# A change to a kernel

A Trainium2 kernel in raw Bass for eight cores. Each change is traced through the code before it is run; then its result is given, and at the end why.

## The inputs

From the reference program:

~~~python
D_MODEL = 2048
BATCH = 4
SEQ = 2048
DEPTH = 1
DEC_BATCH = 8
DEC_SEQ = 8
PAST_LEN = 16384
PAGE_SIZE = 128
N_HEADS_A = 8
HEAD_DIM = 128
D_ATTN = N_HEADS_A * HEAD_DIM
D_CONV = D_MODEL - D_ATTN
CONV_WIDTH = 31
DILATED_PATTERNS = ((128, 1), (512, 4), (2048, 16))
MAX_WINDOW = max(w for w, _ in DILATED_PATTERNS)
BAND_BLOCK = 128
D_FF = 4 * D_MODEL
D_IN = 3 * D_ATTN + 2 * D_CONV
LN_EPS = 1e-5
DN_ALPHA = (2 * DEPTH) ** 0.25
DN_BETA = (8 * DEPTH) ** -0.25
ATTN_SCALE = HEAD_DIM ** -0.5
kernel_name = 'hymba_dilated_attn_conformer_conv_decode_step'
def setup_inputs(seed: int = 0) -> dict:
    key = jax.random.key(seed)
    ks = jax.random.split(key, 18)
    n_buf = min(MAX_WINDOW, PAST_LEN)
    nrm = lambda k, shape, scale: jax.random.normal(k, shape, jnp.float32) * scale
    return {
        'x_prompt': nrm(ks[0], (BATCH, SEQ, D_MODEL), 1.0),
        'x_sample': nrm(ks[1], (DEC_BATCH, DEC_SEQ, D_MODEL), 1.0),
        'cache_k': nrm(ks[2], (DEPTH, DEC_BATCH, n_buf, N_HEADS_A, HEAD_DIM), 1.0),
        'cache_v': nrm(ks[3], (DEPTH, DEC_BATCH, n_buf, N_HEADS_A, HEAD_DIM), 1.0),
        'state_conv': nrm(ks[4], (DEPTH, DEC_BATCH, CONV_WIDTH - 1, D_CONV), 0.5),
        'w_in': nrm(ks[5], (DEPTH, D_MODEL, D_IN), D_MODEL ** -0.5),
        'w_dw': nrm(ks[6], (DEPTH, CONV_WIDTH, D_CONV), CONV_WIDTH ** -0.5),
        'b_dw': nrm(ks[7], (DEPTH, D_CONV), 0.02),
        'ln_conv_g': 1.0 + nrm(ks[8], (DEPTH, D_CONV), 0.02),
        'ln_conv_b': nrm(ks[9], (DEPTH, D_CONV), 0.02),
        'w_out': nrm(ks[10], (DEPTH, D_ATTN + D_CONV, D_MODEL), (D_ATTN + D_CONV) ** -0.5 * DN_BETA),
        'ln1_g': 1.0 + nrm(ks[11], (DEPTH, D_MODEL), 0.02),
        'ln1_b': nrm(ks[12], (DEPTH, D_MODEL), 0.02),
        'w_up': nrm(ks[13], (DEPTH, D_MODEL, D_FF), D_MODEL ** -0.5),
        'w_down': nrm(ks[14], (DEPTH, D_FF, D_MODEL), D_FF ** -0.5 * DN_BETA),
        'ln2_g': 1.0 + nrm(ks[15], (DEPTH, D_MODEL), 0.02),
        'ln2_b': nrm(ks[16], (DEPTH, D_MODEL), 0.02),
    }
~~~

## The kernel

This version passes the check below. Parts that the changes do not touch are left out, as marked.

~~~python
import numpy as np
import concourse.bass as bass
import concourse.mybir as mybir
from concourse.bass_utils import run_bass_kernel_spmd
F32 = mybir.dt.float32
BF16 = mybir.dt.bfloat16
AF = mybir.ActivationFunctionType
ALU = mybir.AluOpType
D = 2048
NP = 1024
NS = 8
NT = NP + NS
DIN = 5120
DFF = 8192
ALPHA = float(2.0 ** 0.25)
# ... lines 16 to 37 left out
    def up(self, name, *event, by=1):
        self.count[name] = self.count.get(name, 0) + by
        self.table[(name,) + event] = self.count[name]
        return self.sem(name), by
    def up16(self, name, *event):
        return self.up(name, *event, by=16)
    def at(self, name, *event):
        return 1 if self.known is None else self.known[(name,) + event]
# ... lines 46 to 48 left out
    def wait_ge(self, name, *event):
        value = self.marks.at(name, *event)
        if self.seen.get(name, 0) < value:
            self.seen[name] = value
            self.h.wait_ge(self.marks.sem(name), value)
def conv_order():
    order = [(0, j) for j in range(7)]
# ... lines 56 to 64 left out
def att_order():
# ... lines 66 to 69 left out
    steps, later, wo = [], [], 0
    for n in range(len(items) + 3):
# ... lines 72 to 96 left out
            wo += 1
        while later and later[0][0] <= n:
# ... lines 99 to 105 stand in the diff
PRODUCT = {"M2": ("X2", "B11"), "M4": ("A22", "TC"), "M1": ("X1", "TA"), "M5": ("X5", "B22"), "M3": ("A11", "TB"),
           "M7": ("X7", "TE"), "M6": ("X6", "TD")}
TEMPS = ("C21", "C22", "C11", "C12")
def weight_order():
    order = [("up0", 0, p) for p in range(4)] + [("U", 1, 0)] + [("D", 0, i) for i in range(4)]
    for b in range(1, 7):
# ... lines 112 to 114 left out
        order += [("D", b, i) for i in range(4)]
    return order + [("up7", 7, p) for p in range(4)] + [("dn7", 7, i) for i in range(4)]
# ... lines 117 to 122 stand in the diff
        ks = (2 * k2, 2 * k2 + 1)
        out += [("sub", t, k) for k in ks] + [("mul", t, k) for k in ks]
        out += [("hT", t, c) for k in ks for c in range(4 * k, 4 * k + 4)]
    return out
def back_order():
# ... lines 128 to 164 stand in the diff
            else:
                steps += [[("hsum", "TD"), ("hsum", "TE")], [("hsum", "TA")], [("hsum", "TC")], [], [],
# ... lines 167 to 171 left out
        kind, b, p = WORDER[s]
# ... lines 173 to 235 left out
    return steps
# ... lines 237 to 247 stand in the diff
            bank[s] = (2 * (u % 4), 2)
# ... lines 249 to 253 left out
def front_banks():
    order = [("gl", ch, ti, x) for ch in range(1, 8) for ti in range(3) for x in "ag"]
# ... lines 256 to 262 left out
    bank = {g: (6 + i) % 8 for i, g in enumerate(order)}
# ... lines 264 to 279 left out
def _build(nc, M):
    def din(name, shape):
# ... lines 282 to 288 stand in the diff
    woutP_d = din("woutP", [16, 128, 2048])
    wupP_d = din("wupP", [32, 128, 4096])
# ... lines 291 to 307 left out
    ks_d = dout("ks", [2040, 1024])
# ... lines 309 to 315 stand in the diff
    cur = [base]
    def region(nbytes):
        o = cur[0]
        cur[0] += (nbytes + 31) // 32 * 32
# ... lines 320 to 333 stand in the diff
        t = at(name, so[0], shape, dt)
        so[0] += (nbytes + 31) // 32 * 32
# ... lines 336 to 347 left out
    so[0] = SM + 7200
# ... lines 349 to 357 stand in the diff
    u_ext = at("u_ext", CV + 18784, [128, 8, 1092], BF16)
    cacc = at("cacc", CV, [128, 8, CE], F32)
# ... lines 360 to 364 left out
    KT = at("KT", KTO, [128, 8, 2048], BF16)
    VN = at("VN", VNO, [128, 16, 1024], BF16)
    vst = [at("vst%d" % i, SL + 16384 + i * 1024, [128, 256], F32) for i in range(4)]
# ... lines 368 to 375 stand in the diff
    EP = [at("EP%d" % i, TMP + i * 1024, [128, 512], BF16) for i in range(6)]
# ... lines 377 to 401 stand in the diff
    ATT = att_order()
# ... lines 403 to 405 left out
        if kind in ("S", "sS", "sO", "sT"):
            S_BANK[(kind, key[0])] = len(S_BANK) % 4
    N_OF = {tuple(s[2:]): s[1] for s in ATT if s[0] == "S"}
    def ps(bank, n, p=128):
        return banks[bank][:p, :n]
# ... lines 411 to 506 left out
    def sp_front(sp):
        sp.h.dma_start(out=pch, in_=pch_d).then_inc(*M.up16("pch", 0))
        sp.h.dma_start(out=lnT, in_=lnT_d).then_inc(*M.up16("lnT", 0))
        sp.wait_ge("u", 7, 2)
        sp.h.dma_start(out=convT_d, in_=u32).then_inc(*M.up16("convT", "last"))
# ... lines 512 to 521 left out
        for hp in range(4):
            for tt in range(8, 17):
# ... lines 524 to 531 left out
                if tt == 15:
                    sp.h.dma_start(out=vscr_v[:, :, hp * 256:hp * 256 + 256], in_=VN[:, :, hp * 256:hp * 256 + 256]) \
                        .then_inc(*M.up16("vscr%d" % hp, 0))
        for vi in range(4):
            M.up("vst%d" % vi, "last", by=0)
    def v16_load(sp, hp):
# ... lines 538 to 541 left out
            sp.wait_ge("att", "pv", N_OF[(2 * hp - 3, 1, 5)])
# ... lines 543 to 550 stand in the diff
        for kind, *key in ATT:
# ... lines 552 to 556 left out
    def pe_front(pe):
        held = {}
        def take(bank):
            if bank in held:
                pe.wait_ge(*held[bank])
        def group(out, pairs, event):
            n = len(pairs)
            for i, (l, r) in enumerate(pairs):
                mm = pe.h.matmul(out, l, r, start=(i == 0), stop=(i == n - 1))
            mm.then_inc(*M.up("pj", *event))
        for c in range(16):
            for j in range(2):
                pe.wait_ge("half%d%d" % (j, c // 8), 0)
                pe.wait_ge("xo%d" % (c // 2), 0)
                for ti, (t0, n) in enumerate(XT3):
                    mm = pe.h.matmul(ps(3 * j + ti, n), slots[:, j, c, :], xo[:, c, t0:t0 + n],
# ... lines 573 to 638 left out
        def take(bank):
            if bank in held:
                pe.wait_ge(*held[bank])
# ... lines 642 to 755 left out
        act.h.mul(out=lnA, in_=lnT[:, 0:2, :], mul=ALPHA).then_inc(*M.up("lnA", 0))
# ... lines 757 to 782 left out
        act.h.copy(out=u6c, in_=u_ext[:, 6, :]).then_inc(*M.up("u6c", 0))
# ... lines 784 to 800 left out
        order = [(q, ch) for q in range(3) for ch in range(8)]
# ... lines 802 to 812 left out
                        act.h.mul(out=S1[:, c0:c0 + cn], in_=ps(FB[("st", q, 0)], cn), mul=1.0 / 1024.0) \
# ... lines 814 to 943 left out
        for q, (t0, n) in enumerate(CT3):
# ... lines 945 to 952 left out
            dve.h.scalar_tensor_tensor(out=Q1[:, t0:t0 + n], in0=ps(FB[("st", q, 1)], n), scalar=1.0 / 1024.0,
                                       in1=csq[i % 2][:, :n], op0=ALU.mult, op1=ALU.subtract) \
                .then_inc(*M.up("cv", q))
        for q, (t0, n) in enumerate(CT3):
# ... lines 957 to 976 left out
    def dve_att(dve):
        for kind, *key in ATT:
# ... lines 979 to 1004 left out
            elif kind == "sO":
# ... lines 1006 to 1014 left out
                dve.h.tensor_scalar(out=ao_s[0:8, (h % 4) * 128:(h % 4 + 1) * 128], in0=o[0:8, 0:128],
# ... lines 1016 to 1022 stand in the diff
    def w_buf(s):
# ... lines 1024 to 1027 left out
        kind, b, p = WORDER[s]
# ... lines 1029 to 1033 left out
    COPY = {"M2": "C22", "M4": "C11", "M5": "C12"}
    FREED = {"M1": "g", "M3": "k3", "M7": "g7", "M6": "k6"}
    U_STEPS = [s for s, w in enumerate(WORDER) if w[0] == "U"]
    def xs(s):
        return U_STEPS.index(s) % 2
# ... lines 1039 to 1053 stand in the diff
        k = 4 * (4 * (b - 1) + p) + TEMPS.index(q) - 5
        if k < 0:
            return "hid", 0, 3, "C22"
# ... lines 1057 to 1069 stand in the diff
            if dc > 1:
                pool.wait_ge("lnQ", x, t, dc - 1)
            pool.h.tensor_tensor(out=Q[:, :n], in0=Q[:, :n], in1=g[:, :n], op=ALU.add) \
                .then_inc(*M.up("lnQ", x, t, dc))
        for kind, *key in BACK:
# ... lines 1075 to 1081 stand in the diff
                    square_sum("L", t, i, ln2[t % 2][1], tmp[SQ2.index((i, t)) % 2], TL[t][1])
            elif kind == "wp":
# ... lines 1084 to 1090 stand in the diff
                    pool.wait_ge(*w_done(N_RING - 5 if s < N_RING + 7 else N_RING - 1))
                stage, b, p = WORDER[s]
                src = (wupP_d if stage in ("up0", "U", "up7") else wdnP_d)[4 * b + p]
                pool.h.dma_start(out=buf, in_=src.rearrange("p (q n) -> p q n", q=4)).then_inc(*M.up16(name, "w", s))
            elif kind == "ws" and key[1] > 0:
                s, x = key
                r, name = w_buf(s)
# ... lines 1098 to 1104 stand in the diff
                        .then_inc(*M.up("wsP", s, 2))
                else:
# ... lines 1107 to 1109 left out
    def sp_back(sp):
        for kind, *key in BACK:
            if kind == "xr":
# ... lines 1113 to 1119 stand in the diff
                sp.wait_ge("bk", "Ux", 6, 3, "M6")
                for i in range(2):
                    sp.wait_ge("hsave%d" % i, 0)
                    sp.h.dma_start(out=(cB[0] if i == 0 else oA[1]).rearrange("p c n -> p (c n)"), in_=hscr_d[i]) \
                        .then_inc(*M.up16("hload%d" % i, 0))
            elif kind == "copy":
                i, b = key
                sp.wait_ge("bk", "dn", b, 3, 2)
# ... lines 1128 to 1138 left out
        sp.wait_ge("copy", "last")
        sp.wait_ge("yout", "last")
    def pe_back(pe, held):
        def take(bank, n=2):
            for b in range(bank, bank + n):
                if b in held:
                    pe.wait_ge(*held[b])
        def hold(bank, n, event):
            for b in range(bank, bank + n):
                held[b] = event
# ... lines 1149 to 1167 stand in the diff
            if w in ("X5", "X2"):
# ... lines 1169 to 1177 left out
        for step in BACK:
            kind, key = step[0], step[1:]
# ... lines 1180 to 1192 stand in the diff
                s, f2 = fc % 4, fc // 4
# ... lines 1194 to 1200 stand in the diff
                hold(b, nb, ("rl0",) + key)
            elif kind == "Ux":
                blk, p, x = key
# ... lines 1204 to 1210 stand in the diff
                wide(b, [(wt[:, c, :], H[h][:, c, :]) for c in range(8)], step)
                hold(b, nb, ("cp", blk, p, x) if x in COPY else ("ud", blk, p, FREED[x]))
            elif kind == "dn":
                blk, dc, t = key
                j, h2 = dc % 8, dc // 8
                s = WSTEP[("D", blk, j // 2)]
                b, nb = BB[step]
# ... lines 1218 to 1222 left out
                for p in range(4):
                    for q in ("C11", "C12", "C21", "C22"):
                        pe.wait_ge("hid", blk, p, q)
                    for f2 in range(2):
                        mm = pe.h.matmul(ps(b, n), w[:, (1, 0, 3, 2)[2 * h2 + f2], j % 2, p, :],
                                         hid[(4 * blk + p) % 5][:, f2, t0:t0 + n], start=(k == 0), stop=(k == 7))
                        k += 1
                mm.then_inc(*M.up("bk", *step))
                hold(b, 1, ("acc",) + step)
            elif kind == "up7":
                fc, t = key
                s, f2 = N_RING + fc % 4, fc // 4
                b, nb = BB[step]
                take(b, nb)
                pe.wait_ge(w_buf(s)[1], "w", s)
# ... lines 1238 to 1246 stand in the diff
                dc = DC7[i]
                s, u, h2 = N_RING + 4 + dc % 8 // 2, dc % 2, dc // 8
                b, nb = BB[step]
                take(b, nb)
# ... lines 1251 to 1259 stand in the diff
                t0, n = TL[t]
                if i == 0:
                    take(6, 1)
                pe.wait_ge("acc", "dn7", i, t)
                mm = pe.h.matmul(ps(6, n), ones2, acc[:, DC7[i], t0:t0 + n], start=(i == 0), stop=(i == 15))
                if i == 15:
                    mm.then_inc(*M.up("bk", "statL", t, 0))
                    hold(6, 1, ("mean", "statL", t))
            elif kind in ("stat", "statL"):
# ... lines 1269 to 1275 stand in the diff
                    b, nb = 6 if i == 0 else BB[step][0] if two_banks else 7, 2 if two_banks else 1
                    take(b, nb)
                    pe.wait_ge("ones2", 0)
                    pe.wait_ge(("lnS", "lnQ")[i], x, t, 15)
                    if two_banks:
                        wide(b, [(ones2, src)], (kind, t, i))
                    else:
                        pe.h.matmul(ps(b, n), ones2, src[:, :n], start=True, stop=True) \
                            .then_inc(*M.up("bk", kind, t, i))
                    hold(b, nb, ("mean" if i == 0 else "var", kind, t))
    def act_back(act):
        for step in BACK:
# ... lines 1288 to 1294 stand in the diff
                else:
# ... lines 1296 to 1310 stand in the diff
                act.wait_ge("lnv", kind, t)
                act.h.activation(out=Q[:, :n], in_=v[:, :n], func=AF.Exp, scale=-0.5).then_inc(*M.up("rs", kind, t))
# ... lines 1313 to 1337 stand in the diff
                g = temp_of(b, p, q)
                act.wait_ge("ud", b, p, {"C21": "a", "C12": "b", "C11": "g7", "C22": "k6"}[q])
                act.h.activation(out=g, in_=g, func=AF.Relu).then_inc(*M.up("rl", *key))
                act.wait_ge("rl", *key)
                if n >= 5:
                    act.wait_ge(*w_done(WSTEP[("D", (n - 5) // 4, 3)]))
                t0 = HALF * (q[2] == "2")
                act.h.activation(out=hid[n % 5][:, int(q[1] == "2"), t0:t0 + HALF], in_=g, func=AF.Square) \
                    .then_inc(*M.up("hid", *key))
# ... lines 1347 to 1356 stand in the diff
                i, t = key
                t0, n = TL[t]
                a, Q = acc[:, DC7[i], t0:t0 + n], ln2[t % 2][1]
                act.wait_ge("acc", *step)
                if i == 0:
                    if t >= 2:
                        act.wait_ge("nrm", "mulL", t - 2, 3)
                    act.h.activation(out=Q[:, :n], in_=a, func=AF.Square).then_inc(*M.up("sqr", "L", t, 0))
# ... lines 1365 to 1369 left out
            elif kind == "y":
# ... lines 1371 to 1373 left out
                act.wait_ge("nrm", "mulL", t, c // 4)
                act.h.activation(out=a, in_=a, func=AF.Identity, scale=lnT[:, 2, c:c + 1],
                                 bias=lnT[:, 3, c:c + 1]).then_inc(*M.up("y", t, c))
    def dve_back(dve):
        acc_last = {}
        def sum_add(x, t, dc, S, first, a, n):
# ... lines 1380 to 1416 stand in the diff
                    dve.wait_ge(*(("acc", "dn7", 15, t) if last else ("acc", "out", t, 15)))
                else:
                    dve.wait_ge("rs", "stat" + last, t)
                    dve.wait_ge("nrm", "sub" + last, t, k)
                dve.h.tensor_tensor(out=a, in0=a, in1=(S if kind[:3] == "sub" else Q)[:, :n].unsqueeze(1)
                                    .to_broadcast([128, 4, n]), op=ALU.subtract if kind[:3] == "sub" else ALU.mult) \
# ... lines 1423 to 1446 stand in the diff
                r, name = w_buf(s)
# ... lines 1448 to 1452 left out
            elif kind == "uc":
                b, p, x = key
                M1, M3, M7, M6 = (two(BB[("Ux", b, p, m)][0]) for m in FREED)
                C21, C22, C11, C12 = (temp_of(b, p, q) for q in TEMPS)
                if x == "a":
                    dve.wait_ge("cp", b, p, "M2")
                    dve.wait_ge("cp", b, p, "M4")
                    dve.wait_ge(*temp_before(b, p, "C21"))
                    ins = dve.h.tensor_tensor(out=C21, in0=C22, in1=C11, op=ALU.add)
                elif x == "g5":
                    dve.wait_ge("cp", b, p, "M5")
                    dve.wait_ge("ud", b, p, "g")
                    ins = dve.h.tensor_tensor(out=C11, in0=C11, in1=C12, op=ALU.subtract)
# ... lines 1466 to 1492 stand in the diff
                t0, n = T3[t]
# ... lines 1494 to 1500 stand in the diff
                elif blk == 1:
                    dve.wait_ge("acc", "dn", 0, dc, t)
                    dve.h.scalar_tensor_tensor(out=a, in0=p, scalar=lnA[:, 1, dc:dc + 1], in1=a, op0=ALU.add,
                                               op1=ALU.add).then_inc(*M.up("acc", *step))
                else:
                    dve.wait_ge("acc", "dn", blk - 1, dc, t)
                    dve.h.tensor_tensor(out=a, in0=p, in1=a, op=ALU.add).then_inc(*M.up("acc", *step))
# ... lines 1508 to 1518 stand in the diff
                    sum_add("L", t, i, ln2[t][0], (("L", t, 0), acc[:, 0, t0:t0 + n]), a, n)
# ... lines 1520 to 1538 left out
        sp = Engine(nc.sync, M)
# ... lines 1540 to 1547 left out
ORDER = np.concatenate([np.arange(512), NP + np.arange(4), 512 + np.arange(512), NP + 4 + np.arange(4)])
def _quadrants(w_up, w_down):
    up = w_up.reshape(2, 8, 128, 8, 2, 4, 128).transpose(3, 5, 2, 4, 0, 1, 6)
    up = np.stack([up[:, :, :, 0, 1], up[:, :, :, 0, 0], up[:, :, :, 1, 1], up[:, :, :, 1, 0]], axis=3)
# ... lines 1552 to 1591 left out
def kernel(x_prompt, x_sample, cache_k, cache_v, state_conv, w_in, w_dw, b_dw, ln_conv_g, ln_conv_b,
# ... lines 1593 to 1602 left out
    lnT = np.ascontiguousarray(np.stack([f(a)[0].reshape(16, 128).T for a in (ln1_g, ln1_b, ln2_g, ln2_b)], axis=1))
# ... lines 1604 to 1609 left out
    for c in range(8):
        b, half = c // 2, c % 2
# ... lines 1612 to 1618 stand in the diff
        in_maps.append(dict(
            xTP=xTP, xc=tile_x(ctx), xo=tile_x(np.concatenate([ctx[NP - 32:], xres], axis=0)),
# ... lines 1621 to 1633 left out
    cp = np.zeros((1, 4, 30, 1024), np.float32)
# ... lines 1635 to 1656 left out
~~~

## The check

Each version is built for the chip and then run in the instruction-level simulator with its race detector on. The run must end, and the outputs must be finite and agree with the reference within bounds. A version can fail by a data race, a semaphore race, a deadlock, NaN or inf, wrong values, a read of memory that it has not written, or a refusal by the build. The simulator fills memory that was never written with NaN and refuses most reads of bytes that still belong to an earlier tile. The race detector takes semaphore waits and drains, with what follows from them, as order. Queue order serves between TensorE's matmuls and transposes, except in the row-tile case below; on another engine it does not order a compute instruction's write after an earlier compute instruction's read, whatever the distance. It also counts as data races, when nothing orders them, two engines on one PSUM bank and 32-partition quadrant, reads included; two matmuls from different row tiles of one tiling mode into one bank and quadrant; and two Pool instructions in which different Q7 cores both read or both write the same 16 partitions, the cores being counted from each operand's start partition. A wait on an engine's compute instruction covers its earlier compute instructions. Most reads of SBUF or PSUM bytes last written under another tensor's name are refused, padding included.

## Change 1, to the kernel above

~~~diff
--- before.py
+++ after.py
@@ -99,7 +99,9 @@
             steps.append(later.pop(0)[1])
     return steps + [x[1] for x in later]
 HALF = 516
-TL = [(0, 516), (516, 264), (780, 144), (924, 108)]
+ROW = 520
+LT = [(0, 516), (516, 344), (860, 172)]
+TL = [(0, 392), (392, 344), (736, 184), (920, 112)]
 SILU_PIECES = [[(0, 354, 0, 0)], [(354, 512, 0, 354), (512, 708, 1, 0)],
                [(708, 1024, 1, 196), (1054, 1058, 0, 512), (1058, 1062, 1, 512)]]
 DC7 = [dc for i in range(4) for dc in (2 * i, 2 * i + 1, 2 * i + 8, 2 * i + 9)]
@@ -117,6 +119,12 @@
 WORDER = weight_order()
 WSTEP = {w: s for s, w in enumerate(WORDER)}
 N_RING = WSTEP[("up7", 7, 0)]
+def xr_order():
+    order = [(0, dc) for dc in range(16)]
+    for st in range(20):
+        order += [(t, dc) for t, dc in ((1, st), (2, st - 4)) if 0 <= dc < 16]
+    return order
+XRL = xr_order()
 def norm_order(t):
     out = []
     for k2 in range(2):
@@ -128,37 +136,42 @@
     steps, todo = [], []
     xr_next = [5]
     def xr_load():
-        if xr_next[0] < 32:
+        if xr_next[0] < len(XRL):
             steps.append(("xr", xr_next[0]))
             xr_next[0] += 1
     def drain(n):
         for _ in range(min(n, len(todo))):
             steps.append(todo.pop(0))
-    for t in range(2):
-        for dc in range(16):
-            steps.append(("out", t, dc))
-            xr_load()
-            if t == 1:
-                if dc in (1, 3, 5):
-                    steps.append(("wp", dc // 2))
-                if dc == 13:
-                    steps.append(("wp", 3))
-                if dc == 0:
-                    steps.append(("stat", 0))
-                    todo += norm_order(0)
-                else:
-                    drain(4)
-    drain(99)
+    for dc in range(16):
+        steps.append(("out", 0, dc))
+        xr_load()
+    for st in range(20):
+        for t, dc in ((1, st), (2, st - 4)):
+            if 0 <= dc < 16:
+                steps.append(("out", t, dc))
+                xr_load()
+                if t == 2 and dc in (1, 3, 5, 13):
+                    steps.append(("wp", (1, 3, 5, 13).index(dc)))
+        if st == 0:
+            steps.append(("stat", 0))
+            todo += norm_order(0)
+        elif st == 17:
+            drain(99)
+            steps.append(("stat", 1))
+            todo += norm_order(1)
+        else:
+            drain(2)
     steps.append(("hsave", 0))
     for t in range(2):
         for i in range(8):
             p, fc = i // 2, i // 2 + 4 * (i % 2)
             steps.append(("up0", fc, t))
             if t == 0:
-                if i == 0:
-                    steps.append(("stat", 1))
-                    todo += norm_order(1)
-                drain(6)
+                if i == 1:
+                    drain(99)
+                    steps.append(("stat", 2))
+                    todo += norm_order(2)
+                drain(4)
                 if i == 7:
                     drain(99)
                     steps.append(("hsave", 1))
@@ -237,11 +250,10 @@
 def back_banks(steps):
     bank, i, j, u = {}, 0, 0, 0
     for s in steps:
-        wide = s[0] in ("out", "up0") or (s[0] in ("up7", "dn7") and s[2] == 0)
-        if wide or s[0] == "stat" or s == ("statL", 0):
+        if s[0] == "up0" or s == ("stat", 0) or s[:2] == ("out", 0):
             bank[s] = (2 * (i % 3), 2)
             i += 1
-        elif s[0] in ("up7", "dn7"):
+        elif s[0] in ("out", "up7", "dn7"):
             bank[s] = (j % 6, 1)
             j += 1
         elif s[0] == "Ux":
@@ -282,7 +294,7 @@
         return nc.dram_tensor(name, list(shape), F32, kind="ExternalInput").ap()
     def dout(name, shape):
         return nc.dram_tensor(name, list(shape), F32, kind="ExternalOutput").ap()
-    xTP_d = din("xTP", [2, 16, 128, HALF])
+    xTP_d = din("xTP", [16, 128, NT])
     xo_d = din("xo", [128, 16, NX])
     xc_d = din("xc", [128, 16, NP])
     winP_d = din("winP", [40, 128, 2048])
@@ -309,7 +321,7 @@
     vs_d = dout("vs", [2048, 1024])
     convs_d = dout("convs", [22, 1024])
     vscr_d = nc.dram_tensor("vscr", [2048, 1024], BF16, kind="Internal").ap()
-    hscr_d = nc.dram_tensor("hscr", [2, 128, 8 * HALF], BF16, kind="Internal").ap()
+    hscr_d = nc.dram_tensor("hscr", [2, 128, 8 * ROW], BF16, kind="Internal").ap()
     vscr_v = vscr_d.rearrange("(j p) n -> p j n", p=128)
     vscr_g = vscr_d.rearrange("(m r) n -> m r n", r=16)
     base = (nc.sbuf_base + 31) // 32 * 32
@@ -320,14 +332,14 @@
         return o
     def at(name, off, shape, dt):
         return nc.alloc_sbuf_tensor_at(name, list(shape), dt, offset=off).ap()
-    XC = region(33024)
+    XC = region(33280)
     XO = region(34048)
     KTO = region(32768)
     VNO = region(32768)
     CV = region(36256)
     SL = region(24576)
     TMP = region(11392)
-    SM = region(8000)
+    SM = region(7744)
     assert cur[0] <= nc.sbuf_top, (cur[0], nc.sbuf_top)
     so = [SM]
     def small(name, shape, dt, nbytes):
@@ -349,9 +361,9 @@
     lnT = small("lnT_s", [128, 4, 16], F32, 256)
     lnA = small("lnA", [128, 2, 16], F32, 128)
     eps_c = small("eps_c", [128, 1], F32, 4)
-    assert so[0] <= SM + 8000, so[0] - SM
-    psum = nc.alloc_psum_tensor("psum", [128, 8, 512], F32).ap()
-    banks = [psum[:, i, :] for i in range(8)]
+    assert so[0] <= SM + 7744, so[0] - SM
+    psum = nc.alloc_psum_tensor("psum", [128, 8 * 512], F32).ap()
+    banks = [psum[:, i * 512:(i + 1) * 512] for i in range(8)]
     slots = at("slots", SL, [128, 6, 16, 128], BF16)
     xo = at("xo_s", XO, [128, 16, NX], BF16)
     xc = at("xc_s", XC, [128, 16, NP], BF16)
@@ -368,8 +380,8 @@
     u6c = at("u6c", SL + 20480, [128, 1092], BF16)
     masks = at("masks", SL + 16448, [128, 7, 512], BF16)
     QT = at("QT", XC, [128, 8, NT], BF16)
-    cB = [at("cB%d" % i, XC + 16512 + i * 8256, [128, 8, HALF], BF16) for i in range(2)]
-    kv_off = [XO + 16512, XO + 24768, CV + 25152, SL, SL + 8224]
+    cB = [at("cB%d" % i, XC + 16640 + i * 8320, [128, 8, ROW], BF16) for i in range(2)]
+    kv_off = [XO + 16640, XO + 24896, CV + 25152, SL, SL + 8224]
     kc = [at("kc%d" % i, o, [128, 2048], BF16) for i, o in enumerate(kv_off)]
     vc = [at("vc%d" % i, o + 4096, [128, 16, 129], BF16) for i, o in enumerate(kv_off)]
     v16 = [at("v16_%d" % i, CV + i * 8192, [128, 16, 256], BF16) for i in range(2)]
@@ -377,25 +389,25 @@
     R_ = at("R_", TMP + 6144, [128, 512], F32)
     qc = [at("qc%d" % i, TMP + 8192 + i * 1024, [128, 512], BF16) for i in range(2)]
     ao_s = at("ao_s", TMP + 10240, [8, 512], BF16)
-    oA = [at("oA%d" % i, XO + i * 8256, [128, 8, HALF], BF16) for i in range(2)]
+    oA = [at("oA%d" % i, XO + i * 8320, [128, 8, ROW], BF16) for i in range(2)]
     wo_off = [SL + i * 4096 for i in range(6)] + [CV + 8768 + i * 4096 for i in range(4)] \
-        + [XO + 16512 + (i // 2) * 8256 + (i % 2) * 4096 for i in range(4)] + [XC + i * 4096 for i in range(2)]
+        + [XO + 16640 + (i // 2) * 8320 + (i % 2) * 4096 for i in range(4)] + [XC + i * 4096 for i in range(2)]
     wo = [at("wo%d" % i, o, [128, 2048], BF16) for i, o in enumerate(wo_off)]
     xr = [at("xr%d" % i, CV + 25216 + i * 2080, [128, HALF], F32) for i in range(5)]
     acc = at("acc", KTO, [128, 16, NT], F32)
-    ones2 = at("ones2", XO + 32992, [128, 128], F32)
+    ones2 = at("ones2", XO + 33152, [128, 128], F32)
     tmp = [at("tmp%d" % i, TMP + i * 2080, [128, HALF], F32) for i in range(5)]
-    ln1 = [[at("ln1_%s%d" % (x, t), XC + 8192 + (2 * t + i) * 2080, [128, HALF], F32) for i, x in enumerate("SQ")]
+    ln1 = [[at("ln1_%s%d" % (x, t), XC + 8320 + (0, 4160, 6912)[t] + i * (2080, 1376, 704)[t], [128, LT[t][1]], F32)
+            for i, x in enumerate("SQ")] for t in range(3)]
+    ln2 = [[at("ln2_%s%d" % (x, t), SM + (2 * t + i) * 1568, [128, 392], F32) for i, x in enumerate("SQ")]
            for t in range(2)]
-    ln2 = [[at("ln2_%s%d" % (x, t), SM + t * 4160 + i * (2080, 1056)[t], [128, (HALF, 264)[t]], F32)
-            for i, x in enumerate("SQ")] for t in range(2)]
-    h_sum = {x: at("h_" + x, o, [128, 8, HALF], BF16) for x, o in (("TA", XC), ("TD", XC + 8256), ("TE", XO + 16512))}
+    h_sum = {x: at("h_" + x, o, [128, 8, ROW], BF16) for x, o in (("TA", XC), ("TD", XC + 8320), ("TE", XO + 16640))}
     H = {"B11": oA[0], "B12": oA[1], "TB": oA[1], "B21": cB[0], "TC": cB[0], "B22": cB[1], **h_sum}
     hid = [at("hid%d" % i, CV + 512 + i * 4128 if i < 4 else CV + 25216, [128, 2, NT], BF16) for i in range(5)]
     hid7 = [at("hid7_%d" % i, o, [128, 4, NT], BF16) for i, o in enumerate((CV + 8768, CV + 25216))]
     raw = [at("raw%d" % i, o, [128, 4, 1024], BF16)
-           for i, o in enumerate((CV + 17024, XO + 24768, SL + 8192, SL + 16384))]
-    last_w = [at("last_w%d" % i, o, [128, 4, 1024], BF16) for i, o in enumerate((XC, XC + 8256, XO + 16512, CV + 512))]
+           for i, o in enumerate((CV + 17024, XO + 24960, SL + 8192, SL + 16384))]
+    last_w = [at("last_w%d" % i, o, [128, 4, 1024], BF16) for i, o in enumerate((XC, XC + 8320, XO + 16640, CV + 512))]
     X52 = [at("X52_%d" % i, o, [128, 2, 1024], BF16) for i, o in enumerate((CV + 29344, SL))]
     X1 = [at("X1_%d" % i, o, [128, 1024], BF16) for i, o in enumerate((CV + 33440, SL + 4096))]
     FB = front_banks()
@@ -543,8 +555,10 @@
         sp.h.dma_start(out=v16[hp % 2], in_=vscr_g[:, :, hp * 256:hp * 256 + 256]).then_inc(*M.up16("v16_%d" % (hp % 2), hp))
     def xr_load(sp, k):
         if k >= 5:
-            sp.wait_ge("acc", "out", (k - 5) // 16, (k - 5) % 16)
-        sp.h.dma_start(out=xr[k % 5], in_=xTP_d[k // 16, k % 16]).then_inc(*M.up16("xr%d" % (k % 5), k))
+            sp.wait_ge("acc", "out", *XRL[k - 5])
+        t, dc = XRL[k]
+        t0, n = LT[t]
+        sp.h.dma_start(out=xr[k % 5][:, :n], in_=xTP_d[dc][:, t0:t0 + n]).then_inc(*M.up16("xr%d" % (k % 5), k))
     def sp_att(sp):
         v16_load(sp, 0)
         v16_load(sp, 1)
@@ -1016,7 +1030,7 @@
                                     scalar1=rc[h % 4][0:8, 0:1], scalar2=None, op0=ALU.mult).then_inc(*M.up("ao", h))
     BACK = back_order()
     BB = back_banks(BACK)
-    SQ1 = [(t, dc) for t in range(2) for dc in range(1, 16)]
+    SQ1 = [(t, dc) for t, dc in XRL if dc > 0]
     SQ2 = [s[1:] for s in BACK if s[0] == "dn7" and s[1] > 0]
     RL0 = [s[1:] for s in BACK if s[0] == "up0"]
     RL7 = [s[1:] for s in BACK if s[0] == "up7"]
@@ -1039,15 +1053,11 @@
     def x_before(s):
         k = U_STEPS.index(s)
         return U_STEPS[k - 2] if k >= 2 else None
-    def two(bank, n=HALF):
-        return psum[:, bank:bank + 2, 0:n // 2]
-    def as_two(ap):
-        return ap.rearrange("p (a n) -> p a n", a=2)
+    def two(bank):
+        return psum[:, bank * 512 + 256:bank * 512 + 256 + HALF]
     def out_of(step):
         b, nb = BB[step]
-        if nb == 2:
-            return two(b), as_two
-        return ps(b, TL[step[2]][1]), lambda ap: ap
+        return two(b) if nb == 2 else ps(b, (LT if step[0] == "out" else TL)[step[1] if step[0] == "out" else step[2]][1])
     def temp_of(b, p, q):
         return tmp[(4 * (4 * (b - 1) + p) + TEMPS.index(q)) % 5]
     def temp_before(b, p, q):
@@ -1057,13 +1067,12 @@
         return "hid", k // 16 + 1, k // 4 % 4, TEMPS[k % 4]
     def stats_of(kind, t):
         if kind == "stat":
-            return ln1[t][0], ln1[t][1], tmp[3 + t], HALF
+            return ln1[t][0], ln1[t][1], tmp[3 + t % 2], LT[t][1]
         return ln2[t % 2][0], ln2[t % 2][1], tmp[4], TL[t][1]
     def stat_out(kind, t, i):
-        n = stats_of(kind, t)[3]
-        if kind == "stat" or t == 0:
-            return two(6 if i == 0 else BB[(kind, t)][0]), as_two
-        return ps(6 + i, n), lambda ap: ap
+        if (kind, t) == ("stat", 0):
+            return two(6 if i == 0 else BB[(kind, t)][0])
+        return ps(6 + i, stats_of(kind, t)[3])
     def pool_back(pool):
         def square_sum(x, t, dc, Q, g, n):
             pool.wait_ge("sqr", x, t, dc)
@@ -1075,7 +1084,7 @@
             if kind == "out":
                 t, dc = key
                 if dc:
-                    square_sum("o", t, dc, ln1[t][1], tmp[SQ1.index((t, dc)) % 3], HALF)
+                    square_sum("o", t, dc, ln1[t][1], tmp[SQ1.index((t, dc)) % 3], LT[t][1])
             elif kind == "dn7":
                 i, t = key
                 if i:
@@ -1084,7 +1093,7 @@
                 s, = key
                 buf, name = w_buf(s)
                 if s < 4:
-                    pool.wait_ge("bk", "out", 1, (1, 3, 5, 13)[s])
+                    pool.wait_ge("bk", "out", 2, (1, 3, 5, 13)[s])
                 elif s < N_RING + 4:
                     pool.wait_ge(*w_done(s - 4))
                 else:
@@ -1098,7 +1107,7 @@
                 pool.wait_ge(name, "w", s)
                 if x == 2:
                     if x_before(s) is None:
-                        pool.wait_ge("acc", "out", 1, 15)
+                        pool.wait_ge("acc", "out", 2, 15)
                     else:
                         pool.wait_ge(*w_done(x_before(s)))
                     pool.h.tensor_tensor(out=X1[xs(s)], in0=r[:, 1, :], in1=r[:, 2, :], op=ALU.add) \
@@ -1113,7 +1122,7 @@
                 xr_load(sp, key[0])
             elif kind == "hsave":
                 i, = key
-                sp.wait_ge("hT", i, 15)
+                sp.wait_ge("hT", 2 * i, 15)
                 sp.h.dma_start(out=hscr_d[i], in_=(cB[0] if i == 0 else oA[1]).rearrange("p c n -> p (c n)")) \
                     .then_inc(*M.up16("hsave%d" % i, 0))
             elif kind == "hload":
@@ -1149,19 +1158,14 @@
         def wide(bank, terms, event):
             n = len(terms)
             for i, (w, x) in enumerate(terms):
-                for a in range(2):
-                    mm = pe.h.matmul(banks[bank + a][:, 0:HALF // 2], w, x[:, a * (HALF // 2):(a + 1) * (HALF // 2)],
-                                     start=(i == 0), stop=(i == n - 1))
+                pe.h.matmul(banks[bank][:, 256:512], w, x[:, 0:256], start=(i == 0), stop=(i == n - 1))
+                mm = pe.h.matmul(banks[bank + 1][:, 0:HALF - 256], w, x[:, 256:HALF], start=(i == 0), stop=(i == n - 1))
             mm.then_inc(*M.up("bk", *event))
-        def tile(step, terms, at_col):
-            b, nb = BB[step]
-            if nb == 2:
-                wide(b, terms, step)
-                return
-            t0, n = at_col
+        def narrow(out, terms):
+            n = len(terms)
             for i, (w, x) in enumerate(terms):
-                mm = pe.h.matmul(ps(b, n), w, x[:, t0:t0 + n], start=(i == 0), stop=(i == len(terms) - 1))
-            mm.then_inc(*M.up("bk", *step))
+                mm = pe.h.matmul(out, w, x, start=(i == 0), stop=(i == n - 1))
+            return mm
         def stationary(s, w):
             r, name = w_buf(s)
             pe.wait_ge(name, "w", s)
@@ -1180,13 +1184,19 @@
             if kind == "out":
                 t, dc = key
                 b, nb = BB[step]
-                take(b)
+                take(b, nb)
                 pe.wait_ge("wo%d" % WO_SLOT[dc], "wo", dc)
                 pe.wait_ge("oA", 7, 1)
                 pe.wait_ge("oAs", 7)
                 pe.wait_ge("silu", 2, 7)
                 w = wo[WO_SLOT[dc]].rearrange("p (c n) -> p c n", c=16)
-                wide(b, [(w[:, e, :], (oA if e < 8 else cB)[t][:, e % 8, :]) for e in range(16)], step)
+                f, n = t > 0, LT[t][1]
+                x0 = LT[t][0] - f * HALF
+                terms = [(w[:, e, :], (oA if e < 8 else cB)[f][:, e % 8, x0:x0 + n]) for e in range(16)]
+                if nb == 2:
+                    wide(b, terms, step)
+                else:
+                    narrow(ps(b, n), terms).then_inc(*M.up("bk", *step))
                 hold(b, nb, ("acc",) + step)
             elif kind == "up0":
                 fc, t = key
@@ -1194,7 +1204,7 @@
                 b, nb = BB[step]
                 take(b)
                 pe.wait_ge(w_buf(s)[1], "w", s)
-                pe.wait_ge("hT", t, 15)
+                pe.wait_ge("hT", 2 * t, 15)
                 w = w_buf(s)[0].rearrange("p q (c n) -> p q c n", c=8)
                 wide(b, [(w[:, (1, 0, 3, 2)[2 * f2 + c // 8], c % 8, :], (oA if c < 8 else cB)[t][:, c % 8, :])
                          for c in range(16)], step)
@@ -1204,7 +1214,7 @@
                 b, nb = BB[step]
                 w, h = PRODUCT[x]
                 wt = stationary(WSTEP[("U", blk, p)], w).rearrange("p (c n) -> p c n", c=8)
-                pe.wait_ge("hT", 1, 15)
+                pe.wait_ge("hT", 2, 15)
                 if h[0] == "T":
                     pe.wait_ge("hsum", h)
                 take(b)
@@ -1238,9 +1248,14 @@
                 for i in range(2):
                     pe.wait_ge("hload%d" % i, 0)
                 w = w_buf(s)[0].rearrange("p q (c n) -> p q c n", c=8)
-                f = TL[t][0] // HALF
-                tile(step, [(w[:, (1, 0, 3, 2)[2 * f2 + c // 8], c % 8, :], (oA if c < 8 else cB)[f][:, c % 8, :])
-                            for c in range(16)], (TL[t][0] % HALF, TL[t][1]))
+                n0, n = TL[t]
+                for f in range(2):
+                    x0, x1 = max(n0, f * HALF), min(n0 + n, (f + 1) * HALF)
+                    if x0 < x1:
+                        mm = narrow(banks[b][:, x0 - n0:x1 - n0],
+                                    [(w[:, (1, 0, 3, 2)[2 * f2 + c // 8], c % 8, :],
+                                      (oA if c < 8 else cB)[f][:, c % 8, x0 - f * HALF:x1 - f * HALF]) for c in range(16)])
+                mm.then_inc(*M.up("bk", *step))
                 hold(b, nb, ("rl7",) + key)
             elif kind == "dn7":
                 i, t = key
@@ -1251,9 +1266,9 @@
                 pe.wait_ge(w_buf(s)[1], "w", s)
                 pe.wait_ge("hid7", 7, t)
                 w = w_buf(s)[0].rearrange("p q (u c n) -> p q u c n", u=2, c=4)
-                n0 = TL[t][0]
-                tile(step, [(w[:, (1, 0, 3, 2)[2 * h2 + fc // 4], u, fc % 4, :], hid7[fc // 4][:, fc % 4, n0:n0 + TL[t][1]])
-                            for fc in range(8)], (0, TL[t][1]))
+                n0, n = TL[t]
+                narrow(ps(b, n), [(w[:, (1, 0, 3, 2)[2 * h2 + fc // 4], u, fc % 4, :], hid7[fc // 4][:, fc % 4, n0:n0 + n])
+                                  for fc in range(8)]).then_inc(*M.up("bk", *step))
                 hold(b, nb, ("acc",) + step)
             elif kind == "peS":
                 t, i = key
@@ -1269,7 +1284,7 @@
                 t = key[0]
                 S, Q, v, n = stats_of(kind, t)
                 x = "o" if kind == "stat" else "L"
-                two_banks = kind == "stat" or t == 0
+                two_banks = (kind, t) == ("stat", 0)
                 for i, src in enumerate((S, Q)):
                     if i == 0 and kind == "statL" and t >= 2:
                         continue
@@ -1288,7 +1303,8 @@
             kind, key = step[0], step[1:]
             if kind == "out":
                 t, dc = key
-                a = acc[:, dc, t * HALF:(t + 1) * HALF]
+                t0, n = LT[t]
+                a = acc[:, dc, t0:t0 + n]
                 act.wait_ge("acc", *step)
                 if dc == 0:
                     act.h.activation(out=ln1[t][1], in_=a, func=AF.Square).then_inc(*M.up("sqr", "o", t, 0))
@@ -1296,15 +1312,14 @@
                     i = SQ1.index((t, dc))
                     if i >= 3:
                         act.wait_ge("lnQ", "o", *SQ1[i - 3])
-                    act.h.activation(out=tmp[i % 3], in_=a, func=AF.Square).then_inc(*M.up("sqr", "o", t, dc))
+                    act.h.activation(out=tmp[i % 3][:, :n], in_=a, func=AF.Square).then_inc(*M.up("sqr", "o", t, dc))
             elif kind in ("stat", "statL"):
                 t = key[0]
                 S, Q, v, n = stats_of(kind, t)
-                p, view = stat_out(kind, t, 0)
                 act.wait_ge("bk", kind, t, 0)
                 if kind == "statL" and t >= 2:
                     act.wait_ge("nrm", "subL", t - 2, 3)
-                act.h.mul(out=view(S[:, :n]), in_=p, mul=1.0 / D).then_inc(*M.up("mean", kind, t))
+                act.h.mul(out=S[:, :n], in_=stat_out(kind, t, 0), mul=1.0 / D).then_inc(*M.up("mean", kind, t))
                 act.wait_ge("var", kind, t)
                 act.h.activation(out=v[:, :n], in_=v[:, :n], func=AF.Ln, bias=eps_c[:, 0:1]) \
                     .then_inc(*M.up("lnv", kind, t))
@@ -1313,25 +1328,27 @@
             elif kind == "hT":
                 t, c = key
                 act.wait_ge("nrm", "mul", t, c // 4)
-                act.h.activation(out=(oA if c < 8 else cB)[t][:, c % 8, :], in_=acc[:, c, t * HALF:(t + 1) * HALF],
-                                 func=AF.Identity, scale=lnT[:, 0, c:c + 1], bias=lnT[:, 1, c:c + 1]) \
+                t0, n = LT[t]
+                f = t > 0
+                act.h.activation(out=(oA if c < 8 else cB)[f][:, c % 8, t0 - f * HALF:t0 + n - f * HALF],
+                                 in_=acc[:, c, t0:t0 + n], func=AF.Identity, scale=lnT[:, 0, c:c + 1], bias=lnT[:, 1, c:c + 1]) \
                     .then_inc(*M.up("hT", t, c))
             elif kind == "up0":
                 fc, t = key
                 q = "C%d%d" % (fc // 4 + 1, t + 1)
                 g = tmp[RL0.index(key) % 3]
                 act.wait_ge("bk", *step)
-                act.wait_ge("lnQ", "o", 1, 15)
-                act.h.activation(out=as_two(g), in_=two(BB[step][0]), func=AF.Relu).then_inc(*M.up("rl0", *key))
+                act.wait_ge("lnQ", "o", 2, 15)
+                act.h.activation(out=g, in_=two(BB[step][0]), func=AF.Relu).then_inc(*M.up("rl0", *key))
                 act.wait_ge("rl0", *key)
-                act.wait_ge("acc", "out", 1, 15)
+                act.wait_ge("acc", "out", 2, 15)
                 act.h.activation(out=hid[fc % 4][:, fc // 4, t * HALF:(t + 1) * HALF], in_=g, func=AF.Square) \
                     .then_inc(*M.up("hid", 0, fc % 4, q))
             elif kind == "cp":
                 b, p, x = key
                 act.wait_ge("bk", "Ux", b, p, x)
                 act.wait_ge(*temp_before(b, p, COPY[x]))
-                act.h.copy(out=as_two(temp_of(b, p, COPY[x])), in_=two(BB[("Ux", b, p, x)][0])).then_inc(*M.up("cp", *key))
+                act.h.copy(out=temp_of(b, p, COPY[x]), in_=two(BB[("Ux", b, p, x)][0])).then_inc(*M.up("cp", *key))
             elif kind == "usq":
                 b, p, q = key
                 n = 4 * b + p
@@ -1347,10 +1364,9 @@
             elif kind == "up7":
                 fc, t = key
                 t0, n = TL[t]
-                p, view = out_of(step)
                 g = tmp[2 + RL7.index(key) % 2][:, :n]
                 act.wait_ge("bk", *step)
-                act.h.activation(out=view(g), in_=p, func=AF.Relu).then_inc(*M.up("rl7", *key))
+                act.h.activation(out=g, in_=out_of(step), func=AF.Relu).then_inc(*M.up("rl7", *key))
                 act.wait_ge("rl7", *key)
                 act.h.activation(out=hid7[fc // 4][:, fc % 4, t0:t0 + n], in_=g, func=AF.Square).then_inc(*M.up("hid7", *key))
             elif kind == "dn7":
@@ -1380,37 +1396,39 @@
             dve.wait_ge(*(("lnS", x, t, dc - 1) if dc > 1 else acc_last[first[0]]))
             dve.h.tensor_tensor(out=S[:, :n], in0=first[1] if dc == 1 else S[:, :n], in1=a, op=ALU.add) \
                 .then_inc(*M.up("lnS", x, t, dc))
+        def hv(x):
+            return H[x][:, :, 0:HALF]
         dve.wait_ge("pj", "q", 7, 2)
         dve.h.memset(ones2, 1.0).then_inc(*M.up("ones2", 0))
         for step in BACK:
             kind, key = step[0], step[1:]
             if kind == "out":
                 t, dc = key
-                k = 16 * t + dc
-                a = acc[:, dc, t * HALF:(t + 1) * HALF]
+                k = XRL.index((t, dc))
+                t0, n = LT[t]
+                a = acc[:, dc, t0:t0 + n]
                 dve.wait_ge("bk", *step)
                 dve.wait_ge("xr%d" % (k % 5), k)
-                dve.h.scalar_tensor_tensor(out=as_two(a), in0=as_two(xr[k % 5]), scalar=ALPHA, in1=two(BB[step][0]),
-                                           op0=ALU.mult, op1=ALU.add).then_inc(*M.up("acc", *step))
+                dve.h.scalar_tensor_tensor(out=a, in0=xr[k % 5][:, :n], scalar=ALPHA, in1=out_of(step), op0=ALU.mult,
+                                           op1=ALU.add).then_inc(*M.up("acc", *step))
                 acc_last[("o", t, dc)] = ("acc",) + step
                 if dc:
                     dve.wait_ge("acc", *step)
-                    sum_add("o", t, dc, ln1[t][0], (("o", t, 0), acc[:, 0, t * HALF:(t + 1) * HALF]), a, HALF)
+                    sum_add("o", t, dc, ln1[t][0], (("o", t, 0), acc[:, 0, t0:t0 + n]), a, n)
             elif kind in ("stat", "statL"):
                 t = key[0]
                 S, Q, v, n = stats_of(kind, t)
-                p, view = stat_out(kind, t, 1)
                 dve.wait_ge("mean", kind, t)
                 dve.h.tensor_tensor(out=v[:, :n], in0=S[:, :n], in1=S[:, :n], op=ALU.mult).then_inc(*M.up("ssq", kind, t))
                 dve.wait_ge("ssq", kind, t)
                 dve.wait_ge("bk", kind, t, 1)
-                dve.h.scalar_tensor_tensor(out=view(v[:, :n]), in0=p, scalar=1.0 / D, in1=view(v[:, :n]),
+                dve.h.scalar_tensor_tensor(out=v[:, :n], in0=stat_out(kind, t, 1), scalar=1.0 / D, in1=v[:, :n],
                                            op0=ALU.mult, op1=ALU.subtract).then_inc(*M.up("var", kind, t))
             elif kind in ("sub", "mul", "subL", "mulL"):
                 t, k = key
                 last = kind[3:]
                 S, Q, v, n = stats_of("stat" + last, t)
-                t0 = TL[t][0] if last else t * HALF
+                t0 = (TL if last else LT)[t][0]
                 a = acc[:, 4 * k:4 * k + 4, t0:t0 + n]
                 if kind[:3] == "sub":
                     dve.wait_ge("mean", "stat" + last, t)
@@ -1423,24 +1441,24 @@
                     .then_inc(*M.up("nrm", *step))
             elif kind == "hsum":
                 x, = key
-                dve.wait_ge("hT", 1, 15)
+                dve.wait_ge("hT", 2, 15)
                 if x in ("TD", "TE"):
                     a, b = ("B11", "B12") if x == "TD" else ("B21", "B22")
-                    dve.wait_ge("nrm", "mul", 1, 3)
-                    ins = dve.h.tensor_tensor(out=H[x], in0=H[a], in1=H[b], op=ALU.add)
+                    dve.wait_ge("nrm", "mul", 2, 3)
+                    ins = dve.h.tensor_tensor(out=hv(x), in0=hv(a), in1=hv(b), op=ALU.add)
                 elif x == "TA":
-                    dve.wait_ge("nrm", "mul", 1, 3)
-                    ins = dve.h.tensor_tensor(out=H[x], in0=H["B11"], in1=H["B22"], op=ALU.add)
+                    dve.wait_ge("nrm", "mul", 2, 3)
+                    ins = dve.h.tensor_tensor(out=hv(x), in0=hv("B11"), in1=hv("B22"), op=ALU.add)
                 elif x == "TC":
                     dve.wait_ge("bk", "up0", 7, 0)
                     dve.wait_ge("hsave0", 0)
                     dve.wait_ge("hsum", "TE")
-                    ins = dve.h.tensor_tensor(out=H[x], in0=H["B21"], in1=H["B11"], op=ALU.subtract)
+                    ins = dve.h.tensor_tensor(out=hv(x), in0=hv("B21"), in1=hv("B11"), op=ALU.subtract)
                 else:
                     dve.wait_ge("bk", "up0", 7, 1)
                     dve.wait_ge("hsave1", 0)
                     dve.wait_ge("hsum", "TD")
-                    ins = dve.h.tensor_tensor(out=H[x], in0=H["B12"], in1=H["B22"], op=ALU.subtract)
+                    ins = dve.h.tensor_tensor(out=hv(x), in0=hv("B12"), in1=hv("B22"), op=ALU.subtract)
                 ins.then_inc(*M.up("hsum", x))
             elif kind == "ws" and key[1] == 0:
                 s = key[0]
@@ -1466,27 +1484,27 @@
                 elif x == "k":
                     dve.wait_ge("bk", "Ux", b, p, "M1")
                     dve.wait_ge("ud", b, p, "a")
-                    ins = dve.h.tensor_tensor(out=as_two(C22), in0=M1, in1=as_two(C22), op=ALU.subtract)
+                    ins = dve.h.tensor_tensor(out=C22, in0=M1, in1=C22, op=ALU.subtract)
                 elif x == "g":
                     dve.wait_ge("bk", "Ux", b, p, "M1")
                     dve.wait_ge("ud", b, p, "a")
-                    ins = dve.h.tensor_tensor(out=as_two(C11), in0=M1, in1=as_two(C11), op=ALU.add)
+                    ins = dve.h.tensor_tensor(out=C11, in0=M1, in1=C11, op=ALU.add)
                 elif x == "b":
                     dve.wait_ge("bk", "Ux", b, p, "M3")
                     dve.wait_ge("ud", b, p, "g5")
-                    ins = dve.h.tensor_tensor(out=as_two(C12), in0=M3, in1=as_two(C12), op=ALU.add)
+                    ins = dve.h.tensor_tensor(out=C12, in0=M3, in1=C12, op=ALU.add)
                 elif x == "k3":
                     dve.wait_ge("bk", "Ux", b, p, "M3")
                     dve.wait_ge("ud", b, p, "k")
-                    ins = dve.h.tensor_tensor(out=as_two(C22), in0=as_two(C22), in1=M3, op=ALU.add)
+                    ins = dve.h.tensor_tensor(out=C22, in0=C22, in1=M3, op=ALU.add)
                 elif x == "g7":
                     dve.wait_ge("bk", "Ux", b, p, "M7")
                     dve.wait_ge("ud", b, p, "g5")
-                    ins = dve.h.tensor_tensor(out=as_two(C11), in0=as_two(C11), in1=M7, op=ALU.subtract)
+                    ins = dve.h.tensor_tensor(out=C11, in0=C11, in1=M7, op=ALU.subtract)
                 else:
                     dve.wait_ge("bk", "Ux", b, p, "M6")
                     dve.wait_ge("ud", b, p, "k3")
-                    ins = dve.h.tensor_tensor(out=as_two(C22), in0=as_two(C22), in1=M6, op=ALU.add)
+                    ins = dve.h.tensor_tensor(out=C22, in0=C22, in1=M6, op=ALU.add)
                 ins.then_inc(*M.up("ud", *key))
             elif kind == "dn":
                 blk, dc, t = key
@@ -1494,7 +1512,7 @@
                 a, p = acc[:, dc, t0:t0 + n], ps(BB[step][0], n)
                 dve.wait_ge("bk", *step)
                 if blk == 0:
-                    dve.wait_ge("hT", 1, 15)
+                    dve.wait_ge("hT", 2, 15)
                     dve.wait_ge("lnA", 0)
                     dve.h.scalar_tensor_tensor(out=a, in0=a, scalar=lnA[:, 0, dc:dc + 1], in1=p, op0=ALU.mult,
                                                op1=ALU.add).then_inc(*M.up("acc", *step))
@@ -1508,11 +1526,10 @@
             elif kind == "dn7":
                 i, t = key
                 t0, n = TL[t]
-                p, view = out_of(step)
                 a = acc[:, DC7[i], t0:t0 + n]
                 dve.wait_ge("bk", *step)
                 dve.wait_ge("acc", "dn", 6, DC7[i], 2)
-                dve.h.tensor_tensor(out=view(a), in0=p, in1=view(a), op=ALU.add).then_inc(*M.up("acc", *step))
+                dve.h.tensor_tensor(out=a, in0=out_of(step), in1=a, op=ALU.add).then_inc(*M.up("acc", *step))
                 acc_last[("L", t, i)] = ("acc",) + step
                 if t < 2 and i:
                     dve.wait_ge("acc", *step)
@@ -1612,7 +1629,7 @@
         own = x_prompt[b, half * NP:(half + 1) * NP]
         xs = x_sample[c]
         xres = np.concatenate([own, xs], axis=0)
-        xTP = np.ascontiguousarray(xres[ORDER].T.reshape(16, 128, 2, HALF).transpose(2, 0, 1, 3))
+        xTP = np.ascontiguousarray(xres[ORDER].T.reshape(16, 128, NT))
         ctx = x_prompt[b, 0:NP] if half == 1 else np.zeros((NP, D), np.float32)
         ck = cache_k[0, c].reshape(2048, 1024)
         cv = cache_v[0, c].reshape(2048, 1024)
~~~

### Trace

1. Hunks in order.
- Constants: `ROW = 520`, `LT` (three tiles for the out stage), `TL` recut to 392/344/184/112.
- `xr_order`/`XRL`: the xr load order, 48 entries.
- `back_order`: tile 1 and tile 2 out steps interleaved at distance four; three stats.
- `back_banks`: pairs only for `up0`, `("stat", 0)` and `("out", 0, *)`; single banks for the rest.
- DRAM: `xTP_d` is [16,128,NT]; `hscr_d` is [2,128,8*ROW].
- Regions: XC +256, SM -256; `psum` becomes flat; `cB`, `oA`, `h_sum` get 520-column rows; `ln1`, `ln2`, `ones2`, `raw`, `last_w`, `wo` and `kv_off` move.
- `xr_load`, `SQ1`, `two`, `out_of`, `stats_of`, `stat_out`: new indexing.
- Pool: waits move to `out 2`. SP: `hsave` waits on `hT` of `2 * i`.
- PE: `wide` splits 256/260; `narrow` replaces `tile`.
- ACT and DVE: `view`/`as_two` removed, `hv` added, waits renamed to tile 2.
- Host: `xTP` reshape.

2. Tiles. `LT` sums to 516+344+172 = 1032 = NT, and `TL` to 392+344+184+112 = 1032. `len(XRL)` is 16 plus 16 for t=1 and 16 for t=2, so 48. Trips: st=0 gives (1,0); st=4 gives (1,4),(2,0); st=19 gives (2,15). `back_order` walks the same pairs, so `XRL.index` matches the issue order. Load k waits on `acc out XRL[k-5]`, the last reader of slot k%5. Closed.

3. Space. XC gains 256 and SM loses 256, so the sum is unchanged: 33280+34048+32768+32768+36256+24576+11392+7744 = 212832 against the same total before. In SM, `ln2` ends at 4*1568 = 6272, below 7200. The `lnT`, `lnA` and `eps_c` slots take 256+128+32 = 416 above 7200, leaving 128 bytes for the small tiles in left-out lines before them; the printed lines do not settle that share.

4. Overlaps. `ln1`: two of 2080, two of 1376 and two of 704 make 8320, from XC+8320 to XC+16640, exactly where `cB0` starts. `cB1` ends at XC+33280. `oA1` ends at XO+16640. `raw1` ends at XO+24960+8192 = XO+33152, where `ones2` begins; it ends at XO+33664, below 34048. The kv buffer at XO+24896 needs 8224 and ends at 33120. `TE` ends at XO+24960. No new overlap of buffers in use at the same time.

5. PSUM pair. `two(b)` is columns b*512+256 to b*512+772: 256 columns in bank b and 260 in bank b+1. `wide` writes `banks[bank][:, 256:512]` and `banks[bank + 1][:, 0:260]`, the same bytes, each matmul in one bank. The Trainium skill's PSUM page limits a matmul to one bank, and the advanced-details page says one instruction may read several PSUM banks, so the single flat read by VectorE or ScalarE is legal.

6. Bank reuse. Does a single `out` land on a pair still being read? PE now does `take(b, nb)`, and `hold` records the `acc` event per bank; (1,0) in bank 0 waits for the accumulation that read it. For stat 0 the mean takes banks 6 and 7; stats 1 and 2 use 6 and 7 singly after `mean` and `var`. Closed.

7. `up7` across the half boundary. `TL[1]` is 392..736: f=0 covers 392..516 into columns 0..124, f=1 covers 516..736 into 124..344. The second `narrow` opens with `start=True` on the same bank. Does clearing the bits harm the first group? Its sixteen matmuls are already finished, only bits and not data are cleared, and the second group names other columns. Closed.

8. hT of tile 1 writes columns 0..344 of `oA[1]`/`cB[1]`, and out tile 2 reads columns 344..516: disjoint. The reads by out tile 1 precede stat 1, on which the norm chain depends. `wp` s waits on `out 2 dc`, later than `out 1 dc`, so all readers of those `wo` slots are done. `v` is `tmp[3 + t % 2]`; stat 2 reuses tmp3 after DVE waited on `rs` of stat 0. Closed.

9. Order of steps. Pool `lnQ o 2 15` follows ACT's square of (2,15), which precedes the first `up0` in ACT's stream; `stat 1` comes after (1,15) at st=15, and `stat 2` after all out steps. No cycle appears.

10. Padding. `cB[0]` and `oA[1]` are now [128, 8, 520]. Who writes columns 516..519? `hT` for t=0 writes `t0 - f * HALF : t0 + n - f * HALF` = 0..516; t=1 writes 0..344; t=2 writes 344..516. `SILU_PIECES` reach destination 512 plus 4 = 516. The remaining `oA` writers are in left-out lines, unchanged from a version where rows were 516 long, so they have no cause to name a column beyond 515. No hunk adds a memset.

11. Who reads them? DVE sums go through `hv(x)`, `H[x][:, :, 0:HALF]`, and `up7`, `up0` and out slice within 516. PE `Ux` passes `H[h][:, c, :]` to `wide`, which slices 0:256 and 256:HALF. But `hsave` has
`sp.h.dma_start(out=hscr_d[i], in_=(cB[0] if i == 0 else oA[1]).rearrange("p c n -> p (c n)"))`,
and `hscr_d` grew to 8*ROW = 4160 to match. The source is every byte of the tile, including four columns, 8 bytes, after each 1032-byte row.

12. What do those bytes hold? `cB0` starts at XC+16640; its first padding is at XC+17672..17680. `xc` ([128,16,1024] BF16, 32768 bytes at XC) covered them, so they were last written under `xc`. `oA1`'s first padding is XO+8320+1032, inside `xo_s`. The check refuses most reads of SBUF bytes last written under another tensor's name, padding included. The `hT` steps that the wait `hT 2 * i` covers write only the data columns. `("hsave", 0)` is an unconditional step and meets the refusal on any schedule.

13. Rest. `hload` writes full tiles from `hscr_d` and would carry the padding back; later readers slice. The host `xTP` reshape matches `xTP_d[dc][:, t0:t0 + n]`.

14. Weighing. The banks, waits and layout close. The whole-tile `hsave` read of unwritten padding in `cB[0]` is certain and comes first, before `oA[1]`'s. A left-out SM share or a left-out full-row writer is the only residual doubt. The forecast is a refused stale read at the first `hsave`.

Verdict before the run: it reads memory that it has not written, or goes out of bounds (chance of passing: 6 in 100).

### Result

The version read memory that it had not written, or went out of bounds.

~~~text
RuntimeError: Attempt to read data for sbuf tensor cB0_86 (id: 49) accessed memory that's potentially conflicting with
  - xc_s_63 (line 334, 
~~~

## Trying a fix

Steps 11 and 12 found this fault. The message's reader, `cB0_86`, is the tile that `hsave` 0 copies whole; `xc_s_63` last wrote its row padding. The message is cut after "line 334, ". Both copies must move only `HALF` columns per row, or `hload` would fetch unwritten scratch.

~~~diff
--- before.py
+++ after.py
@@ -1124,5 +1124,6 @@
                 i, = key
                 sp.wait_ge("hT", 2 * i, 15)
-                sp.h.dma_start(out=hscr_d[i], in_=(cB[0] if i == 0 else oA[1]).rearrange("p c n -> p (c n)")) \
+                sp.h.dma_start(out=hscr_d[i].rearrange("p (c n) -> p c n", c=8)[:, :, 0:HALF],
+                               in_=(cB[0] if i == 0 else oA[1])[:, :, 0:HALF]) \
                     .then_inc(*M.up16("hsave%d" % i, 0))
             elif kind == "hload":
@@ -1130,5 +1131,6 @@
                 for i in range(2):
                     sp.wait_ge("hsave%d" % i, 0)
-                    sp.h.dma_start(out=(cB[0] if i == 0 else oA[1]).rearrange("p c n -> p (c n)"), in_=hscr_d[i]) \
+                    sp.h.dma_start(out=(cB[0] if i == 0 else oA[1])[:, :, 0:HALF],
+                                   in_=hscr_d[i].rearrange("p (c n) -> p c n", c=8)[:, :, 0:HALF]) \
                         .then_inc(*M.up16("hload%d" % i, 0))
             elif kind == "copy":
~~~

Each save now reads [128, 8, 516], the columns that `hT` writes, and each load reads the same scratch columns back, so neither touches padding. The DVE sums and the PE slices already stop at 516. Semaphores and space stay as they are. The remaining risk is a fault after the first `hsave` that the refusal hid, in the narrow tiles of `up7` and `dn7` or in a left-out line; a pass is the likelier outcome. Chance of passing: 85 in 100.

The patched version passed the check.

The pass confirms that the printed readers need only the 516 data columns, and it shows no second fault. It does not prove the `hload` or `oA[1]` part alone, and the patched version was not run on a chip. The patch cures the fault with no added wait and gives up only the flat copy. "Both copies must move only `HALF` columns" is too strong: filling both paddings before `hsave` would also do.

## Why change 1 failed

The rule is the check's own: most reads of SBUF or PSUM bytes last written under another tensor's name are refused, padding included. A wait on `hT` writes nothing, and `hT` itself writes only the data columns. Before the change a row of `cB` or `oA` was `HALF` columns long, so the flat copy in `hsave` held no padding.

On a chip (not run), stale padding would go to `hscr_d` and back; `hv`, `wide`, `narrow` and the out slices stay below 516, so only the checker objects.

The trace in hindsight. Steps 10 to 12 decided it. Step 1 is false in "single banks for the rest": `Ux` keeps its pair, `bank[s] = (2 * (u % 4), 2)`. Step 3 is false in "left-out lines before them": `so[0] = SM + 7200` is directly followed by `lnT`, so 7200+416 = 7616 is fully printed and leaves 128 of 7744. Step 14 repeats it as "A left-out SM share". Step 10 is false in "The remaining `oA` writers are in left-out lines": `hload` and the sum `TB` write `oA[1]` in printed lines, both after its save. Step 10 rested on left-out `oA` writers, step 11 on printed readers; the message settles the doubt for `cB0`. The patched version's pass settles that nothing else fails the check.

To carry over. When a tile's rows are padded, check each read that reaches the padding, a flat DMA copy of the whole tile included, and find who writes the padding under that tile's name before the read.
